# A change to a kernel

A Trainium2 kernel in raw Bass. Each change is traced through the code before it is run; then its result is given, and at the end why.

## The inputs

From the reference program:

~~~python
D_MODEL = 2048
BATCH = 1
SEQ = 128
DEPTH = 2
DEC_BATCH = 1
DEC_SEQ = 128
PAST_LEN = 128
GRID_W = 64
D_MIX = D_MODEL
HEAD_DIM = 128
N_HEADS = (D_MIX // 2) // HEAD_DIM
N_KV_HEADS = 2
GROUP = N_HEADS // N_KV_HEADS
D_ATTN = N_HEADS * HEAD_DIM
D_KV = N_KV_HEADS * HEAD_DIM
ROPE_THETA = 10000.0
Q_BLOCK = 128
D_CONV = D_MIX // 4
CONV_WIDTH = 3
D_RWKV = D_MIX // 4
RWKV_HEAD = 64
RWKV_HEADS = D_RWKV // RWKV_HEAD
DECAY_RANK = 32
A_RANK = 32
GATE_RANK = 96
D_RWKV_IN = 3 * D_RWKV + DECAY_RANK + A_RANK + GATE_RANK
D_IN = D_ATTN + 2 * D_KV + 3 * D_CONV + D_RWKV_IN
SPLIT_IN = [D_ATTN, D_ATTN + D_KV, D_ATTN + 2 * D_KV, D_ATTN + 2 * D_KV + D_CONV,
            D_ATTN + 2 * D_KV + 2 * D_CONV, D_ATTN + 2 * D_KV + 3 * D_CONV]
SPLIT_RWKV = [D_RWKV, 2 * D_RWKV, 3 * D_RWKV, 3 * D_RWKV + DECAY_RANK,
              3 * D_RWKV + DECAY_RANK + A_RANK]
D_FF = -(-(8 * D_MODEL) // (3 * 256)) * 256
N_MOD = 6
EPS = 1e-6
GN_EPS = 64e-5
def setup_inputs(seed: int = 0) -> dict:
    key = jax.random.key(seed)
    ks = jax.random.split(key, 32)
    def nrm(i, shape, scale):
        return jax.random.normal(ks[i], shape, jnp.float32) * scale
    L, D = DEPTH, D_MODEL
    return {
        'x_prompt': nrm(0, (BATCH, SEQ, D), 1.0),
        'x_sample': nrm(1, (DEC_BATCH, DEC_SEQ, D), 1.0),
        'cache_k': nrm(2, (DEC_BATCH, L, PAST_LEN, N_KV_HEADS, HEAD_DIM), 1.0),
        'cache_v': nrm(3, (DEC_BATCH, L, PAST_LEN, N_KV_HEADS, HEAD_DIM), 1.0),
        'state_rwkv': nrm(4, (DEC_BATCH, L, 2, RWKV_HEADS, RWKV_HEAD, RWKV_HEAD), 0.1),
        'c': nrm(5, (DEC_BATCH, D), 1.0),
        'c_ctx': nrm(6, (D,), 1.0),
        'w_ada': nrm(7, (L, D, N_MOD * D), D ** -0.5),
        'b_ada': nrm(8, (L, N_MOD * D), 0.01),
        'norm_g': 1.0 + nrm(9, (L, 4, D), 0.05),
        'w_in': nrm(10, (L, D, D_IN), D ** -0.5),
        'q_norm': 1.0 + nrm(11, (L, HEAD_DIM), 0.05),
        'k_norm': 1.0 + nrm(12, (L, HEAD_DIM), 0.05),
        'conv_w': nrm(13, (L, CONV_WIDTH, D_CONV), CONV_WIDTH ** -0.5),
        'rwkv_mu': 0.5 + nrm(14, (L, D_RWKV_IN), 0.1),
        'rwkv_w0': nrm(15, (L, 2, D_RWKV), 1.0),
        'rwkv_w_up': nrm(16, (L, 2, DECAY_RANK, D_RWKV), 0.1),
        'rwkv_a0': nrm(17, (L, 2, D_RWKV), 0.1),
        'rwkv_a_up': nrm(18, (L, 2, A_RANK, D_RWKV), 0.1),
        'rwkv_g_up': nrm(19, (L, GATE_RANK, D_RWKV), GATE_RANK ** -0.5),
        'rwkv_k_k': 0.85 + nrm(20, (L, D_RWKV), 0.02),
        'rwkv_k_a': 1.0 + nrm(21, (L, D_RWKV), 0.02),
        'rwkv_r_k': nrm(22, (L, RWKV_HEADS, RWKV_HEAD), 0.1),
        'rwkv_ln_g': 1.0 + nrm(23, (L, D_RWKV), 0.05),
        'rwkv_ln_b': nrm(24, (L, D_RWKV), 0.01),
        'w_out': nrm(25, (L, D_MIX, D), D_MIX ** -0.5),
        'w_gate': nrm(26, (L, D, D_FF), D ** -0.5),
        'w_up': nrm(27, (L, D, D_FF), D ** -0.5),
        'w_down': nrm(28, (L, D_FF, D), D_FF ** -0.5),
    }
def setup_inputs(seed=0):
    import zlib
    import numpy as np
    out = dict(_drawn_inputs(seed))
    spreads = {}
    factors = {'state_rwkv': 8.0, 'q_norm': 8.0, 'rwkv_ln_g': 6.694, 'rwkv_ln_b': 54.455}
    for name, (base, spread) in spreads.items():
        noise = np.random.default_rng([zlib.crc32(name.encode()), seed]).standard_normal(out[name].shape)
        drawn = base * np.exp(spread * noise) if base else spread * noise
        out[name] = __import__('jax').numpy.asarray(drawn.astype(out[name].dtype))
    for name, factor in factors.items():
        out[name] = (out[name] * factor).astype(out[name].dtype)
    return out
~~~

## The kernel

This version passes the check below. Parts that the changes do not touch are left out, as marked.

~~~python
from contextlib import ExitStack
import numpy as np
import concourse.bass as bass
from concourse import mybir
F32 = mybir.dt.float32
F32R = mybir.dt.float32r
U32 = mybir.dt.uint32
ALU = mybir.AluOpType
ACT = mybir.ActivationFunctionType
AX = mybir.AxisListType.X
P = 128
LAYERS = 2
# ... lines 13 to 20 left out
D_RW = 512
RW_HEADS, RH = 8, 64
FT = D_RW // P
OFF_CONV = D_ATT
OFF_RW = OFF_CONV + 3 * D_CONV
RANK, GATE_RANK = 32, 96
# ... lines 27 to 47 left out
ADA_EARLY = 8
FFN_CHUNKS = 3 * CPT
C_ID, C_BO, C_BM, C_LV = 0, 128, 256, 384
C_I2 = C_LV + LEVELS * HALF
C_TRI = C_I2 + HALF
C_COS = C_TRI + 2 * 256
C_SIN = C_COS + P
C_SELT = C_SIN + P
C_ONE = C_SELT + 2
C_HALF = C_ONE + P
C_ALL = C_HALF + 1
COL_MU, COL_W0, COL_A0, COL_KK, COL_KA, COL_RK, COL_LG, COL_LB, COL_CV = 0, 14, 22, 30, 34, 38, 42, 46, 50
ROWS_P = 62
# ... lines 61 to 67 stand in the diff
S_LAYER = S_FFN + FF_TILES * 6
def constants():
    c = np.zeros((P, C_ALL), np.float32)
    i = np.arange(P)
    same = lambda b: (i[:, None] // b == i[None, :] // b).astype(np.float32)
    c[:, C_ID:C_ID + P] = np.eye(P)
    c[:, C_BO:C_BO + P] = same(RH)
    c[:, C_BM:C_BM + P] = same(RH) / RH
    for n in range(LEVELS):
        both = same(1 << n) - same(2 << n)
        c[:, C_LV + n * HALF:C_LV + (n + 1) * HALF] = np.concatenate([both[:HALF, :HALF]] * 2)
    c[:, C_I2:C_I2 + HALF] = np.concatenate([np.eye(HALF)] * 2)
    s, t = i[:, None], i[None, :]
# ... lines 81 to 97 left out
def hybrid_trunk(nc, A, O):
    ctx = ExitStack()
    with ctx:
        def sb(name, shape, dt=F32, at=ctx):
            return at.enter_context(nc.sbuf_tensor(name, shape, dt))
        def sem(name):
            return ctx.enter_context(nc.semaphore(name))
# ... lines 105 to 112 left out
        col = sb("col", [P, COLS])
        muh = sb("muh", [P, 14])
        omu = sb("omu", [P, 14])
        oka = sb("oka", [P, 4])
        wla = sb("wla", [64, 2, D_RW])
        wg = sb("wg", [GATE_RANK, D_RW])
# ... lines 119 to 121 left out
        s0all = sb("s0all", [P, 2, FT, RH])
# ... lines 123 to 128 left out
        bank = [ctx.enter_context(nc.psum_tensor(f"bank{i}", [P, NW], F32)) for i in range(8)]
# ... lines 130 to 147 left out
        with ExitStack() as ph:
            uT = sb("uT", [P, 14, 2, 130], F32, ph)
            with ExitStack() as ph2:
                tmp3 = sb("tmp3", [P, 3, 2, P], F32, ph2)
                rkv = sb("rkv", [P, 3, 2, P], F32, ph2)
                kk = sb("kk", [P, 2, P], F32, ph2)
                ksq = sb("ksq", [P, 2, P], F32, ph2)
# ... lines 155 to 157 left out
                wS = sb("wS", [64, 2, P], F32, ph2)
                gS = sb("gS", [GATE_RANK, P], F32, ph2)
# ... lines 160 to 196 left out
        CT = tmp3[:].rearrange("p n g t -> p (n g t)")[:, 0:8 * HALF].rearrange("p (d s t) -> p d s t", d=2, s=4)
        U = ga[:].rearrange("p d g t -> p (d g t)").rearrange("p (d s t) -> p d s t", d=2, s=4)
        Rs = sa_[:, 2:4].rearrange("p d g t -> p (d g) t")
        SA = be[:].rearrange("p d g t -> p (d g) t")
        bgt = cs[:].rearrange("p d g t -> p (d g t)")[:, 0:4 * P].rearrange("p (d n j) -> p d n j", d=2, n=2)
        passed = sem("passed")
        con_in, c_in, x_in = sem("con_in"), sem("c_in"), sem("x_in")
        cs_done = sem("cs_done")
        raw_full = [sem(f"raw_full{n}") for n in range(SLOTS)]
        hi_ready, lo_ready = sem("hi_ready"), sem("lo_ready")
        chunk_used = sem("chunk_used")
        rows_out, ada_post = sem("rows_out"), sem("ada_post")
        evac_v, evac_s = sem("evac_v"), sem("evac_s")
# ... lines 210 to 216 stand in the diff
        rg_m, rg_T = sem("rg_m"), sem("rg_T")
        rr_v, rp_T = sem("rr_v"), sem("rp_T")
        ac_v, rw_S1, rw_S1s, rw_W2, rw_R2 = (sem(n) for n in ("ac_v", "rw_S1", "rw_S1s", "rw_W2", "rw_R2"))
        cv_T, cv_ch, cv_z, cv_m, cv_out = sem("cv_T"), sem("cv_ch"), sem("cv_z"), sem("cv_m"), sem("cv_out")
        at_ms, at_rs, at_qk, at_T = sem("at_ms"), sem("at_rs"), sem("at_qk"), sem("at_T")
        at_ca, at_cv, at_S, at_mx = sem("at_ca"), sem("at_cv"), sem("at_S"), sem("at_mx")
        at_P, at_Pn, at_PT, at_pa, at_pv = sem("at_P"), sem("at_Pn"), sem("at_PT"), sem("at_pa"), sem("at_pv")
        at_O, at_oa, at_ov, kv_out = sem("at_O"), sem("at_oa"), sem("at_ov"), sem("kv_out")
        u_l, u_z = sem("u_l"), sem("u_z")
        u_T, u_a, u_v, mix_hi = sem("u_T"), sem("u_a"), sem("u_v"), sem("mix_hi")
        lr_mix, lr_act, ab_z = sem("lr_mix"), sem("lr_act"), sem("ab_z")
        rw_v, rw_sq, rw_nrm, rw_ns, rw_rs = sem("rw_v"), sem("rw_sq"), sem("rw_nrm"), sem("rw_ns"), sem("rw_rs")
        rw_stage, rw_lr, rw_sig, rw_aa = sem("rw_stage"), sem("rw_lr"), sem("rw_sig"), sem("rw_aa")
        rw_s0, rw_VS, rw_Vt, rw_c, rw_E = sem("rw_s0"), sem("rw_VS"), sem("rw_Vt"), sem("rw_c"), sem("rw_E")
        rw_kr, rw_A, rw_m, rw_S0s = sem("rw_kr"), sem("rw_A"), sem("rw_m"), sem("rw_S0s")
        rw_bo, rw_bon, rw_bg, rw_bgT, rw_bgs = sem("rw_bo"), sem("rw_bon"), sem("rw_bg"), sem("rw_bgT"), sem("rw_bgs")
        rw_mA = sem("rw_mA")
        rw_bv, rw_lo = sem("rw_bv"), sem("rw_lo")
        rw_R, rw_Rs, rw_SA, rw_SAs = sem("rw_R"), sem("rw_Rs"), sem("rw_SA"), sem("rw_SAs")
        lv_X0, lv_C, lv_U, lv_Us, lv_XM, lv_X = (sem(n) for n in ("lv_X0", "lv_C", "lv_U", "lv_Us", "lv_XM", "lv_X"))
        rw_Y, rw_ST, rw_y, rw_mean, rw_yc, rw_y2 = (sem(n) for n in ("rw_Y", "rw_ST", "rw_y", "rw_mean", "rw_yc", "rw_y2"))
        rw_var, rw_vs, rw_vr, rw_o, rw_hi = (sem(n) for n in ("rw_var", "rw_vs", "rw_vr", "rw_o", "rw_hi"))
        ST_v, st_out, y_out = sem("ST_v"), sem("st_out"), sem("y_out")
        ff_s, ff_g, ff_u, ff_T, ff_hi, ff_lo, dn_out = (sem(n) for n in (
# ... lines 241 to 252 left out
        def settle(eng):
            eng.sem_inc(passed, 1)
        def phase_end(eng, who, l, k):
            settle(eng)
# ... lines 257 to 260 left out
            settle(eng)
        class Steps:
            def __init__(self, eng, s, per):
                self.eng, self.s, self.per, self.n = eng, s, per, 0
            def start(self, it):
                self.base, self.n = it * self.per, 0
            def mark(self, ins):
                ins.then_inc(self.s, 1)
                self.n += 1
            def sync(self):
                self.eng.wait_ge(self.s, self.base + self.n)
            def step(self, ins):
                self.mark(ins)
                self.sync()
            def end(self):
                assert self.n == self.per, (self.n, self.per)
        def kept(eng, v):
            return v if isinstance(v, int) else eng.snap(v)
        def col1(c):
            return col[:, c:c + 1]
        def dyn(ap, start, size):
            return ap[:, bass.ds(start, size)]
        block = ctx.enter_context(nc.Block())
        @block.sync
        def _(sp):
# ... lines 286 to 293 left out
            def load_tile(q, w, n0, width=NW):
                for c in range(CPT):
                    load(q, c, w[:, 2 * c:2 * c + 2, bass.ds(n0, width)], width)
            def load_down(q, w, j):
                for c in range(2 * OUT_TILES):
                    n0 = (c // 2) * NW
                    load(q, c, w[:, bass.ds(j * 4 + 2 * (c % 2), 2), n0:n0 + NW])
# ... lines 301 to 337 left out
        def _(act):
            def hi(q, c0, c1, width=NW):
                for c in range(c0, c1):
                    act.wait_ge(raw_full[c % SLOTS], q * 8 + 16 * (c // SLOTS + 1))
                    act.wait_ge(chunk_used, q * 4 + (c + 1 + SLOTS - LEAD))
                    act.activation(hiW[:, c % LEAD, :, 0:width], rawW[:, c % SLOTS, :, 0:width],
                                   ACT.Copy).then_inc(hi_ready, 1)
            def tile_done(q):
                act.wait_ge(chunk_used, q * 4 + (CPT + SLOTS))
            def evac(q, out, b, width=NW):
                tile_done(q)
                act.activation(out, bank[b][:, 0:width], ACT.Copy).then_inc(evac_s, 1)
# ... lines 350 to 352 left out
            def norm(it, tf, sh):
                act.wait_ge(nt_m, it + 1)
                for b in range(8):
# ... lines 356 to 368 left out
                    act.activation(actH[:, 4 * kq:4 * kq + 4, g * P:(g + 1) * P],
                                   tf[:, b % 2].rearrange("p (k t) -> p k t", k=4), ACT.Copy).then_inc(nt_hi, 1)
            def parameters(l, part):
# ... lines 372 to 382 left out
                if part == 1:
                    for c, name in ((COL_KK, "rwkv_k_k"), (COL_KA, "rwkv_k_a"), (COL_LG, "rwkv_ln_g"), (COL_LB, "rwkv_ln_b")):
# ... lines 385 to 390 left out
                if part == 3:
                    tab(wla[0:32], A["rwkv_w_up"][l].rearrange("d r n -> r d n"))
                    tab(wla[32:64], A["rwkv_a_up"][l].rearrange("d r n -> r d n"))
                    tab(wg[:], A["rwkv_g_up"][l])
# ... lines 395 to 401 left out
            def win(l, i0, i1):
                qw, sw = l * Q_LAYER + Q_WIN, l * (WIN_TILES + OUT_TILES)
                for i in range(i0, i1):
# ... lines 405 to 408 left out
                    act.activation(hiW[:, i % LEAD, :, 0:width], rawW[:, i % SLOTS, :, 0:width],
                                   ACT.Copy).then_inc(hi_ready, 1)
                    if i >= CPT + LEAD - 1 and i % CPT == LEAD - 1:
                        win_out(l, t - 1)
            def win_out(l, t):
                n0, width = t * NW, WIN_LAST if t == WIN_TILES - 1 else NW
                act.wait_ge(chunk_used, (l * Q_LAYER + Q_WIN) * 4 + (t * CPT + CPT + SLOTS))
                act.activation(proj[:, 1, n0:n0 + width], bank[(1, 3)[t % 2]][:, 0:width], ACT.Copy).then_inc(evac_s, 1)
            def heads_in(l, g):
# ... lines 418 to 425 left out
                act.activation(qT[:, 0:4], bank[4][:].rearrange("p (h t) -> p h t", h=4), ACT.Copy).then_inc(at_ca, 1)
                act.wait_ge(at_T, it * 3 + 3)
                act.activation(kT[:, :, 0:nk].rearrange("p v (s t) -> p s v t", t=P),
                               bank[6][:, 0:2 * nk].rearrange("p (s v t) -> p s v t", v=2, t=P), ACT.Copy).then_inc(at_ca, 1)
# ... lines 430 to 438 left out
            def probs(l, g):
                it = l * 2 + g
                act.wait_ge(at_PT, it * 2 + 1)
                for k in range(g + 1):
                    e = act.activation(pT[:, k, 0:4], bank[4 + 2 * k][:].rearrange("p (h t) -> p h t", h=4), ACT.Copy)
                e.then_inc(at_pa, 1)
            def heads_out(l, g):
                act.wait_ge(at_O, (l * 2 + g) * 2 + 1)
                act.activation(mixF[:, 0:4, g * P:(g + 1) * P], bank[6][:].rearrange("p (h t) -> p h t", h=4),
                               ACT.Copy).then_inc(at_oa, 1)
            def conv(l):
                for g in range(2):
                    act.wait_ge(cv_T, l * 6 + (g + 1))
                    act.activation(chT[:, g], bank[4 + g][:].rearrange("p (f t) -> p f t", f=4), ACT.Copy).then_inc(cv_ch, 1)
            def turn_u(l, b):
                act.wait_ge(u_T, l * 7 + (2 * b + 1))
                act.activation(uT[:, 4 * b:4 * b + 4, 0, 1:129], bank[(6, 4)[b % 2]][:].rearrange("p (f t) -> p f t", f=4),
                               ACT.Copy).then_inc(u_a, 1)
            def turn_low(l):
                act.wait_ge(u_T, l * 7 + 7)
                act.activation(uT[0:64, 12, :, 1:129], bank[4][0:64, 0:256].rearrange("p (g t) -> p g t", g=2), ACT.Copy)
                act.activation(uT[0:GATE_RANK, 13, :, 1:129],
                               bank[4][0:GATE_RANK, 256:512].rearrange("p (g t) -> p g t", g=2), ACT.Copy).then_inc(u_l, 1)
            def rwkv(l):
# ... lines 463 to 473 stand in the diff
                        e = act.activation(sig[d], bank[1][:, d * 256:(d + 1) * 256], ACT.Sigmoid,
                                           bias=dyn(col, f + (COL_W0 + 4 * d), 1))
                    e.then_inc(rw_sig, 1)
                    for d in range(2):
                        e = act.activation(aa[d], bank[2][:, d * 256:(d + 1) * 256], ACT.Sigmoid,
                                           bias=dyn(col, f + (COL_A0 + 4 * d), 1))
                    e.then_inc(rw_aa, 1)
                    act.wait_ge(rw_ns, it + 1)
                    act.activation(ksq[:], nrm[:], ACT.Sqrt).then_inc(rw_rs, 1)
                    act.wait_ge(rw_VS, it + 1)
                    act.activation(Vt[:], bank[3][:, 0:256].rearrange("p (g c) -> p g c", g=2), ACT.Copy).then_inc(rw_Vt, 1)
                    act.wait_ge(rw_c, it + 1)
# ... lines 486 to 491 left out
                    part = bass.ds(f * 3, 3)
                    act.activation(actH[:, part], mixF[:, part], ACT.Copy).then_inc(mix_hi, 1)
                    act.wait_ge(rw_R, it + 1)
                    act.activation(Rs, bank[6][:].rearrange("p (n i) -> p n i", n=4), ACT.Copy).then_inc(rw_Rs, 1)
                    def levels(n, q, first=False):
                        for w in range(2):
                            for d in range(2):
                                if w or not first:
                                    act.wait_ge(lv_U, n + (2 * w + d + 3))
                                    act.activation(U[:, d], bank[d][:, 0:4 * HALF].rearrange("p (s t) -> p s t", s=4),
                                                   ACT.Copy).then_inc(lv_Us, 1)
                            if w == 0 and first:
                                act.wait_ge(rw_bgT, it + 1)
                                act.activation(bgt, bank[7][:].rearrange("p (d n j) -> p d n j", d=2, n=2),
                                               ACT.Copy).then_inc(rw_bgs, 1)
                    levels(it * (2 * LEVELS), qa + 2, first=True)
                    for v in range(1, LEVELS // 2):
                        levels(kept(act, it * (2 * LEVELS) + v * 4), kept(act, qa + 2 + v * 2))
                    for half, (done, said) in enumerate(((rw_S1, rw_S1s), (rw_SA, rw_SAs))):
                        act.wait_ge(done, it + 1)
                        for d in range(2):
                            hs = halves[d][half]
                            e = act.activation(SA[hs, 2 * d:2 * d + 2], bank[7][hs, 2 * d * P:(2 * d + 2) * P].rearrange(
                                "p (n i) -> p n i", n=2), ACT.Copy, scale=-1.0)
                        e.then_inc(said, 1)
                    act.wait_ge(rw_ST, it + 1)
                    act.activation(STs[:], bank[1][:, 0:2 * RH].rearrange("p (d j) -> p d j", d=2), ACT.Copy).then_inc(ST_v, 1)
                    act.wait_ge(ST_v, it + 1)
                    for d in range(2):
                        act.dma_start(O["new_rwkv"][0][l][d].rearrange("(f h) i j -> f (h i) j", h=2)[f],
# ... lines 522 to 527 stand in the diff
                    act.activation(yy[3], yy[2], ACT.Sqrt).then_inc(rw_vr, 1)
                    act.wait_ge(rw_o, it + 1)
                    act.activation(actH[:, bass.ds(f + 12, 1), :], yy[0].unsqueeze(1), ACT.Copy).then_inc(rw_hi, 1)
                    act.wait_ge(st_out, it * 32 + 32)
                    settle(act)
            def ffn(l):
                ql = l * Q_LAYER
                def gate(q, j):
                    tile_done(q)
                    for g in range(2):
                        act.activation(sg[:, g], bank[g][:], ACT.Sigmoid).then_inc(ff_s, 1)
                def turned(j):
                    for g in range(2):
                        act.wait_ge(ff_T, l * (2 * FF_TILES) + j * 2 + (g + 1))
                        act.activation(ffH[:, :, g * P:(g + 1) * P],
                                       bank[4 + g][:].rearrange("p (k t) -> p k t", k=4), ACT.Copy).then_inc(ff_hi, 1)
                def high(j, i0, i1):
                    for i in range(i0, i1):
# ... lines 546 to 549 left out
                        act.activation(hiW[:, i % LEAD], rawW[:, at % SLOTS], ACT.Copy).then_inc(hi_ready, 1)
# ... lines 551 to 581 left out
            act.activation(csv, bank[0][:, 0:2 * KT].rearrange("p (g k) -> p g k", g=2), ACT.Copy).then_inc(cs_done, 1)
# ... lines 583 to 642 left out
        def _(pool):
# ... lines 644 to 651 left out
            for l in range(LAYERS):
                pool.wait_ge(sq_in, l * 8 + 2)
                settle(pool)
                pool.tensor_scalar(ms, ss, 1.0 / D, EPS, ALU.mult, ALU.add).then_inc(ms_in, 1)
                stats(0, l)
                pool.wait_ge(rs_in, l * 4 + 1)
                settle(pool)
# ... lines 659 to 664 left out
                settle(pool)
                pool.memset(mT[:], 0.0).then_inc(cv_z, 1)
                pool.wait_ge(at_O, l * 4 + 4)
                settle(pool)
                pool.memset(uT[:, :, :, 0:1], 0.0)
                pool.memset(uT[:, :, :, 129:130], 0.0).then_inc(u_z, 1)
                pool.wait_ge(u_T, l * 7 + 7)
                settle(pool)
                pool.memset(AE[:], 0.0)
                pool.memset(BF[:], 0.0).then_inc(ab_z, 1)
                pool.wait_ge(ab_z, l + 1)
                settle(pool)
                for f in range(FT):
                    it = kept(pool, l * FT + f)
                    for h in range(2):
                        hs = slice(RH * h, RH * h + RH)
                        e = pool.tensor_copy(s0bd[hs, :, hs], s0all[hs, :, bass.ds(f, 1), :].rearrange("p d f j -> p (d f) j"))
                    e.then_inc(rw_s0, 1)
# ... lines 683 to 688 stand in the diff
                    for d in range(2):
                        pool.wait_ge(rw_mA, it * 2 + (d + 1))
                        for k, hs in enumerate(halves[0]):
                            settle(pool)
                            pool.tensor_copy(AC[hs, d], AE[hs, d, :, hs]).then_inc(ac_v, 1)
                            pool.wait_ge(ac_v, it * 4 + (2 * d + k + 1))
                    settle(pool)
                    for d in range(2):
                        pool.tensor_tensor(CT[:, d], AC[:, d],
                                           con[:, C_LV:C_LV + HALF].unsqueeze(1).broadcast_to([P, 4, HALF]),
                                           ALU.mult).then_inc(lv_C, 1)
                    pool.wait_ge(lv_C, it * (2 * LEVELS) + 2)
                    settle(pool)
                    for d in range(2):
                        e = pool.tensor_tensor(X[:, d, :, HALF:P], CT[:, d], unit, ALU.add)
                    e.then_inc(lv_X0, 1)
                    pool.wait_ge(lv_X0, it + 1)
                    settle(pool)
                    for v in range(1, LEVELS):
                        n = kept(pool, it * (2 * LEVELS) + v * 2)
                        for d in range(2):
                            pool.wait_ge(lv_U, n + (d + 1))
                            settle(pool)
                            pool.tensor_tensor(CT[:, d], AC[:, d],
                                               con[:, bass.ds(v * HALF + C_LV, HALF)].unsqueeze(1).broadcast_to([P, 4, HALF]),
                                               ALU.mult).then_inc(lv_C, 1)
                    pool.wait_ge(lv_C, it * (2 * LEVELS) + 2 * LEVELS)
                    settle(pool)
# ... lines 717 to 725 left out
        def _(pe):
# ... lines 727 to 880 left out
            def turn_low(l):
                evacuated(l, 9)
                pe.wait_ge(u_a, l * 3 + 2)
                settle(pe)
                for g in range(2):
                    c = OFF_RW + 12 * P
                    pe.transpose(bank[4][0:64, g * P:(g + 1) * P], proj[:, g, c:c + 64], ident)
                    e = pe.transpose(bank[4][0:GATE_RANK, 256 + g * P:256 + (g + 1) * P], proj[:, g, c + 64:c + 160], ident)
                e.then_inc(u_T, 1)
            def rwkv(l):
                pe.wait_ge(u_v, l * 3 + 3)
                settle(pe)
                for f in range(FT):
                    it = kept(pe, l * FT + f)
                    qa = kept(pe, l * Q_LAYER + Q_ADA2 + f * 8)
                    flat = lambda t: t.rearrange("p g t -> p (g t)")
# ... lines 897 to 902 stand in the diff
                        mm(bank[2][:, d * 256:(d + 1) * 256], wS[32:64, d], flat(xwa[32:64]))
                    mm(bank[6][:, 0:256], gS[:], flat(xg[:])).then_inc(rw_lr, 1)
                    pe.wait_ge(rw_sq, it + 1)
                    mm(bank[0][:, 0:256], blk1, flat(ksq[:])).then_inc(rw_nrm, 1)
                    pe.wait_ge(rw_v, it + 1)
                    pe.wait_ge(rw_s0, it + 2)
                    for g in range(2):
                        pe.transpose(bank[3][:, g * P:(g + 1) * P], rkv[:, 2, g], ident)
                    for d in range(2):
                        e = pe.transpose(bank[3][:, 256 + d * P:256 + (d + 1) * P], s0bd[:, d], ident)
                    e.then_inc(rw_VS, 1)
                    pe.wait_ge(rr_v, it * 4 + 1)
                    ada_chunks(qa + 2, 0, 6, 7)
                    pe.wait_ge(rw_sig, it + 1)
                    for d in range(2):
                        pe.wait_ge(rw_kr, it * 2 + (d + 1))
                        if d == 1:
                            pe.wait_ge(rw_Vt, it + 1)
                            pe.wait_ge(rw_S0s, it + 1)
                        for m, left in enumerate((be, ga)):
                            if d == 1 and m == 1:
                                pe.wait_ge(rw_mA, it * 2 + 1)
                                settle(pe)
                            for g in range(2):
                                for h in range(2):
                                    hs = slice(RH * h, RH * h + RH)
                                    e = mm(bank[AB_BANK[d][m][h]][:, g * 256:(g + 1) * 256], left[hs, d, g],
# ... lines 930 to 937 stand in the diff
                                mm(bank[6][:, n * P:(n + 1) * P], KR[:, d, g, 0], S0s[:, d], True, False)
                            for h in range(2):
                                e = mm(bank[6][:, n * P + h * RH:n * P + (h + 1) * RH], BF[:, d, 2 * g + h, 0:P],
                                       Vt[:, g, h * RH:(h + 1) * RH], g == 0, True)
                    e.then_inc(rw_R, 1)
                    pe.wait_ge(rw_bo, it + 1)
                    mm(bank[3][:, 0:256], blk1, flat(nrm[:])).then_inc(rw_bon, 1)
                    pe.wait_ge(rw_bv, it + 1)
                    settle(pe)
                    def levels(n, m, v, first=False):
                        for w in range(2):
                            for d in range(2):
                                pe.wait_ge(lv_C, n + (2 * w + d + 1))
                                pe.wait_ge(lv_X, n + (2 * w + d + 1))
                                settle(pe)
# ... lines 953 to 958 left out
                            for d in range(2):
# ... lines 960 to 962 left out
                                settle(pe)
# ... lines 964 to 985 left out
                    for half, (ready, done) in enumerate(((rw_Rs, rw_S1), (rw_R2, rw_SA))):
                        pe.wait_ge(ready, it + 1)
                        settle(pe)
# ... lines 989 to 996 left out
                        if half == 0:
# ... lines 998 to 1000 left out
                            settle(pe)
# ... lines 1002 to 1020 left out
                    e.then_inc(rw_Y, 1)
# ... lines 1022 to 1119 left out
            for l in range(LAYERS):
# ... lines 1121 to 1125 left out
                settle(pe)
# ... lines 1127 to 1161 left out
                pe.wait_ge(ST_v, (l + 1) * FT)
                for i in range(4):
                    free(l, WIN_TILES + i)
                    if i == 1:
                        pe.wait_ge(rw_vs, (l + 1) * FT)
                    gemm(sl + (S_WOUT + i * 2), (0, 1) if i % 2 == 0 else (2, 3), mixed=(l + 1) * FT + 1)
                phase_end(pe, "pe", l, 1)
                residual(l * 2, 2)
                phase_end(pe, "pe", l, 2)
                norm(l * 2 + 1, xs)
                ffn(l)
                phase_end(pe, "pe", l, 3)
                residual(l * 2 + 1, 5)
                phase_end(pe, "pe", l, 4)
        @block.vector
# ... lines 1177 to 1182 stand in the diff
                    dve.wait_ge(hi_ready, s * 4 + (c + 1))
                    slot = c % SLOTS
                    TT(loW[:, slot, :, 0:width], rawW[:, slot, :, 0:width], hiW[:, c % LEAD, :, 0:width].bitcast(F32),
                       ALU.subtract).then_inc(lo_ready, 1)
            def tile_done(q):
                dve.wait_ge(chunk_used, q * 4 + (CPT + SLOTS))
            def evac(q, out, b, width=NW):
                tile_done(q)
                dve.tensor_copy(out, bank[b][:, 0:width]).then_inc(evac_v, 1)
            mod = modT[:].rearrange("p m k g -> p (m k g)")
            def ada(q, i, a):
                for t in range(2):
# ... lines 1195 to 1197 left out
                for t in range(2):
                    dve.wait_ge(ada_post, a + (t + 1))
                    dve.tensor_copy(mod[:, bass.ds(i * 16 + 8 * t, 8)], bank[4 + t][:, 0:8])
            def scaled(it, xs):
                dve.wait_ge(sq_in, it * 4 + 2)
                TS(ms, ss, 1.0 / D, EPS, ALU.mult, ALU.add).then_inc(ms_in, 1)
                dve.wait_ge(rs_in, it * 2 + 1)
                for g in range(2):
                    TS(xs[:, g], x[:, g], rstd[:, g:g + 1], None, ALU.mult).then_inc(xs_in, 1)
            def norm(it, tf, sh, ng):
                bias = lambda p: col[:, COL_B + p * KT:COL_B + (p + 1) * KT].unsqueeze(2).broadcast_to([P, KT, 2])
                S.step(TT(modT[:, sh], modT[:, sh], bias(sh), ALU.add))
                S.step(TT(modT[:, sh + 1], modT[:, sh + 1], bias(sh + 1), ALU.add))
                S.step(TS(modT[:, sh + 1], modT[:, sh + 1], 1.0, None, ALU.add))
                TT(modT[:, sh + 1], modT[:, sh + 1],
                   col[:, COL_NG + ng * KT:COL_NG + (ng + 1) * KT].unsqueeze(2).broadcast_to([P, KT, 2]), ALU.mult).then_inc(nt_m, 1)
# ... lines 1214 to 1220 left out
                for b in range(0, 8, 2):
# ... lines 1222 to 1225 left out
                    for j in range(4):
                        k = 4 * kq + j
                        e = TS(tf[:, 0, j * P:(j + 1) * P], bank[4 + b % 4][:, j * P:(j + 1) * P],
                               modT[:, sh + 1, k, 0:1], modT[:, sh, k, 0:1], ALU.mult, ALU.add)
# ... lines 1230 to 1232 left out
            def residual(it, part, ng):
                cols = lambda c: col[:, c:c + KT].unsqueeze(2).broadcast_to([P, KT, 2])
                S.step(TT(modT[:, part], modT[:, part], cols(COL_B + part * KT), ALU.add))
                TT(modT[:, part], modT[:, part], cols(COL_NG + ng * KT), ALU.mult).then_inc(rg_m, 1)
                dve.wait_ge(sq_in, it * 4 + 4)
                TS(ms, ss, 1.0 / D, EPS, ALU.mult, ALU.add).then_inc(ms_in, 1)
                dve.wait_ge(rs_in, it * 2 + 2)
                for g in range(2):
                    for n in range(4):
                        c = slice(n * NW, (n + 1) * NW)
                        dve.wait_ge(rg_T, it * 8 + (4 * g + n + 1))
                        S.mark(STT(xs[:, g, c], o[:, g, c], rstd[:, g:g + 1], bank[4 * g + n][:], ALU.mult, ALU.mult))
                    S.sync()
                    S.mark(TT(x[:, g], x[:, g], xs[:, g], ALU.add))
# ... lines 1247 to 1262 left out
            def head_squares(l):
                dve.wait_ge(evac_v, l * (WIN_TILES + OUT_TILES) + 5)
                dve.wait_ge(evac_s, l * (WIN_TILES + OUT_TILES) + 5)
                for g in range(2):
                    S.mark(TT((qc, qs)[g], raw_heads(g), raw_heads(g), ALU.mult))
                win(l, 28, 29)
                S.sync()
                for g in range(2):
                    S.mark(dve.tensor_reduce(qst[:, 64 + 10 * g:74 + 10 * g], (qc, qs)[g], AX, ALU.add))
                S.sync()
                TS(qst[:, 84:104], qst[:, 64:84], 1.0 / HD, EPS, ALU.mult, ALU.add).then_inc(at_ms, 1)
                win(l, 29, 31)
            def head_rows(l, g):
# ... lines 1276 to 1280 left out
                S.step(TT(qk[:], raw_heads(g), per_head(qst[:, 104 + 10 * g:114 + 10 * g], 10, HD), ALU.mult))
            def head_gains(l, g):
                S.mark(TT(qk[:, 0:NH], qk[:, 0:NH], qkw[:, 0:1].broadcast_to([P, NH, HD]), ALU.mult))
                return TT(qk[:, NH:], qk[:, NH:], qkw[:, 1:2].broadcast_to([P, NKV, HD]), ALU.mult)
            def rope_parts(l):
                table = lambda c: con[:, c:c + HD].unsqueeze(1).broadcast_to([P, 10, HD])
                S.mark(TT(qc, qk[:], table(C_COS), ALU.mult))
                for b in range(2):
                    part = lambda t, b: t.rearrange("p h (a b c) -> p h a b c", a=2, b=2)[:, :, :, b]
                    sin = con[:, C_SIN:C_SIN + HD].rearrange("p (a b c) -> p a b c", a=2, b=2)[:, :, b]
                    S.mark(TT(part(qs, b), part(qk[:], 1 - b), sin.unsqueeze(1).broadcast_to([P, 10, 2, 32]), ALU.mult))
            def rope_sum(l):
                S.sync()
                TT(qk[:], qc, qs, ALU.add).then_inc(at_qk, 1)
# ... lines 1295 to 1297 left out
            def maxima(l, g):
                nk = P if g == 0 else 2 * P
                per = NW // nk
                for b in range(NH // per):
                    dve.wait_ge(at_S, l * 6 + 2 * g + (b + 1))
                    S.mark(dve.tensor_reduce(qst[:, 30 + per * b:30 + per * (b + 1)],
                                             bank[4 + b][:].rearrange("p (h s) -> p h s", h=per), AX, ALU.max))
                S.sync()
                TS(qst[:, 40:48], qst[:, 30:38], -SCALE, None, ALU.mult).then_inc(at_mx, 1)
            def sums(l, g):
                nk = P if g == 0 else 2 * P
                dve.wait_ge(at_P, l * 2 + (g + 1))
                S.step(dve.reciprocal(qst[:, 56:64], qst[:, 48:56]))
# ... lines 1311 to 1320 left out
            def conv(l):
# ... lines 1322 to 1328 left out
                for f in range(4):
                    S.mark(TS(cv[:, f], mT[:, f, :, 0:128], col1(COL_CV + f), None, ALU.mult))
                win(l, 54, 55)
                for w in (1, 2):
                    S.sync()
                    for f in range(4):
                        S.mark(STT(cv[:, f], mT[:, f, :, w:w + 128], col1(COL_CV + 4 * w + f), cv[:, f], ALU.mult, ALU.add))
                    win(l, 54 + w, 55 + w)
                S.sync()
                for g in range(2):
                    dve.wait_ge(cv_T, l * 6 + (5 + g))
                    TT(mixF[:, 8:12, g * P:(g + 1) * P], cv[:, :, g], bank[4 + g][:].rearrange("p (f t) -> p f t", f=4),
                       ALU.mult).then_inc(cv_out, 1)
            def turn_u(l, b):
# ... lines 1343 to 1348 stand in the diff
                dve.wait_ge(u_a, l * 3 + 3)
                lr = ((12, 64, xwa), (13, GATE_RANK, xg))
                for n, (k, w, out) in enumerate(lr):
                    S.mark(TT(tmp3[0:w, n], uT[0:w, k, :, 0:128], uT[0:w, k, :, 2:130], ALU.add))
                S.sync()
                for n, (k, w, out) in enumerate(lr):
                    S.mark(TS(tmp3[0:w, n], tmp3[0:w, n], muh[0:w, k:k + 1], None, ALU.mult))
                S.sync()
                for n, (k, w, out) in enumerate(lr):
                    e = STT(out[:], uT[0:w, k, :, 1:129], omu[0:w, k:k + 1], tmp3[0:w, n], ALU.mult, ALU.add)
                e.then_inc(lr_mix, 1)
                dve.wait_ge(lr_mix, l + 1)
                settle(dve)
                flat = lambda t: t.rearrange("p g t -> p (g t)")
                for f in range(FT):
# ... lines 1364 to 1384 stand in the diff
                    dve.wait_ge(rw_sig, it + 1)
                    for d in range(2):
                        for g in range(2):
                            R.mark(dve.tensor_tensor_scan(cs[:, d, g, 1:129], ones, sig[d][:, g * P:(g + 1) * P], 0.0,
                                                          ALU.mult, ALU.add))
                    dve.wait_ge(rw_nrm, it + 1)
                    TS(flat(nrm[:]), bank[0][:, 0:256], KK_EPS, None, ALU.add).then_inc(rw_ns, 1)
                    R.sync()
                    mid = cs[:, :, :, 64:65].rearrange("p d g o -> p d (g o)")
                    TS(amid[:, 0:4].rearrange("p (d g) -> p d g", d=2), mid, ALPHA, None, ALU.mult)
                    TS(amid[:, 4:8].rearrange("p (d g) -> p d g", d=2), mid, -ALPHA, None, ALU.mult).then_inc(rw_c, 1)
                    dve.wait_ge(rw_aa, it + 1)
                    for d in range(2):
                        R.mark(TS(flat(kd[:, d]), aa[d], dyn(col, f + COL_KA, 1), dyn(oka, f, 1), ALU.mult, ALU.add))
                    R.mark(dve.tensor_copy(flat(gT[:]), bank[6][:, 0:256]))
                    R.sync()
                    for d in range(2):
                        R.mark(TT(kd[:, d], kd[:, d], k_, ALU.mult))
                    dve.wait_ge(rw_rs, it + 1)
                    R.step(dve.reciprocal(ksq[:], ksq[:]))
                    R.step(TT(kk[:], kk[:], ksq[:], ALU.mult))
                    for d in range(2):
                        R.mark(TT(flat(be[:, d]), flat(kk[:]), aa[d], ALU.mult))
                    R.sync()
                    dve.wait_ge(rw_E, it + 1)
                    for d in range(2):
                        Ei, Ex, Ev = ((E1[:, d, :, 1:129], E1[:, d, :, 0:128], E2[:, d, :, 1:129]) if d == 0 else
                                      (E2[:, d, :, 0:128], E2[:, d, :, 1:129], E1[:, d, :, 0:128]))
                        TT(KR[:, d, :, 0], kk[:], Ex, ALU.mult)
# ... lines 1414 to 1417 left out
                    for d, mid in ((0, E2[:, 0, 1, 0:1]), (1, E1[:, 1, 1, 128:129])):
                        e = TS(S0s[:, d], bank[3][:, 256 + d * P:256 + (d + 1) * P], mid, None, ALU.mult)
                    e.then_inc(rw_S0s, 1)
                    for d in range(2):
# ... lines 1422 to 1425 left out
                        settle(dve)
                        for m, (dst, done) in enumerate(((AE, rw_mA), (BF, rw_m))):
# ... lines 1428 to 1431 left out
                    part = bass.ds(f * 3, 3)
                    dve.wait_ge(mix_hi, it + 1)
                    TT(actL[:, part], mixF[:, part], actH[:, part].bitcast(F32), ALU.subtract)
                    R.mark(TT(nrm[:], kd[:, 0], kd[:, 1], ALU.add))
                    R.step(TS(ksq[:], r_, dyn(col, f + COL_RK, 1), None, ALU.mult))
                    TT(nrm[:], nrm[:], ksq[:], ALU.mult).then_inc(rw_bo, 1)
                    for d, end in ((0, E1[:, 0, 0, 128:129]), (1, E2[:, 1, 0, 0:1])):
                        TS(bg0[:, d, 0], be[:, d, 0], end, None, ALU.mult)
                        e = TS(bg0[:, d, 1], ga[:, d, 0], end, None, ALU.mult)
# ... lines 1441 to 1445 left out
                    def levels(n, m, v, first=False):
                        for w in range(2):
                            for d in range(2):
                                if w == 0 and first:
                                    dve.wait_ge(lv_U, n + (d + 3))
                                    TT(X[:, d, :, 0:HALF], X[:, d, :, 0:HALF],
                                       bank[d][:, 0:4 * HALF].rearrange("p (s t) -> p s t", s=4), ALU.add).then_inc(lv_X, 1)
                                else:
                                    dve.wait_ge(lv_XM, m + (2 * w + d - 1))
                                    TT(X[:, d], X[:, d], bank[2 + d][:].rearrange("p (s t) -> p s t", s=4),
                                       ALU.add).then_inc(lv_X, 1)
                            if w == 0 and v < 2:
                                dve.wait_ge(rp_T, it * 4 + v + 1)
                                dve.tensor_copy(mod[:, bass.ds(f * 32 + v * 8 + 64, 8)], bank[5][:, 0:8])
                    for v in range(LEVELS // 2):
# ... lines 1461 to 1466 stand in the diff
                        e = TT(Rs[two, 2 * d:2 * d + 2], Rs[two, 2 * d:2 * d + 2],
                               bank[6][two, 2 * d * P:(2 * d + 2) * P].rearrange("p (n i) -> p n i", n=2), ALU.add)
# ... lines 1469 to 1474 stand in the diff
                    dve.wait_ge(rw_y, it + 1)
                    dve.wait_ge(rw_mean, it + 1)
                    TT(y0, y0, bank[2][:, 0:256], ALU.subtract).then_inc(rw_yc, 1)
                    tile_done(qa + 6)
                    dve.tensor_copy(rows3[:, 1], bank[3][:]).then_inc(rr_v, 1)
                    if f == FT - 1:
                        lo(l * S_LAYER + S_WOUT, 0, 2)
                    dve.wait_ge(rw_yc, it + 1)
                    dve.wait_ge(rw_var, it + 1)
                    TS(y2, bank[2][:, 256:512], GN_EPS, None, ALU.add).then_inc(rw_vs, 1)
                    dve.wait_ge(rw_vr, it + 1)
                    R.step(dve.reciprocal(y3, y3))
                    R.step(TT(y0, y0, y3, ALU.mult))
                    R.step(TS(y0, y0, dyn(col, f + COL_LG, 1), dyn(col, f + COL_LB, 1), ALU.mult, ALU.add))
                    R.step(TT(y0, y0, flat(nrm[:]), ALU.add))
                    TT(y0, y0, flat(gT[:]), ALU.mult).then_inc(rw_o, 1)
                    dve.wait_ge(rw_hi, it + 1)
                    TT(actL[:, bass.ds(f + 12, 1)], y0.unsqueeze(1), actH[:, bass.ds(f + 12, 1)].bitcast(F32),
                       ALU.subtract).then_inc(rw_lo, 1)
                    dve.wait_ge(rp_T, it * 4 + 4)
                    dve.tensor_copy(mod[:, bass.ds(f * 32 + 88, 8)], bank[5][:, 0:8])
                    R.end()
            def ffn(l):
# ... lines 1498 to 1516 left out
                def add_down(n):
                    for g in range(2):
                        out = o[:, g, n * NW:(n + 1) * NW]
                        e = TT(out, out, bank[(0 if n % 2 == 0 else 4) + g][:], ALU.add)
# ... lines 1521 to 1595 left out
            for l in range(LAYERS):
# ... lines 1597 to 1603 left out
                S.step(dve.tensor_copy(col[:], bank[1][:, 0:COLS]))
                S.mark(TS(muh[:], col[:, COL_MU:COL_MU + 14], 0.5, None, ALU.mult))
                S.mark(TS(omu[:], col[:, COL_MU:COL_MU + 14], -1.0, 1.0, ALU.mult, ALU.add))
                S.step(TS(oka[:], col[:, COL_KA:COL_KA + 4], -1.0, 1.0, ALU.mult, ALU.add))
# ... lines 1608 to 1622 left out
                S.step(head_gains(l, 1))
# ... lines 1624 to 1671 left out
                S.end()
# ... lines 1673 to 1691 left out
~~~

## The check

Each version is built for the chip and then run in the instruction-level simulator with its race detector on. The run must end, and the outputs must be finite and agree with the reference within bounds. A version can fail by a data race, a semaphore race, a deadlock, NaN or inf, wrong values, a read of memory that it has not written, or a refusal by the build. The simulator fills memory that was never written with NaN and refuses most reads of bytes that still belong to an earlier tile.

## Change 1, to the kernel above

~~~diff
--- before.py
+++ after.py
@@ -61,7 +61,7 @@
 COL_NG = ROWS_P
 COL_B = COL_NG + 4 * KT
 COLS = COL_B + 6 * KT
-VSTEPS, FSTEPS = 68, 27
+VSTEPS, FSTEPS, MSTEPS = 68, 20, 7
 BARS = 5
 S_WOUT = WIN_TILES * 2
 S_FFN = S_WOUT + OUT_TILES * 2
@@ -210,7 +210,7 @@
         par_rows, par_tabs = sem("par_rows"), sem("par_tabs")
         prm_zero, cols_T = sem("prm_zero"), sem("cols_T")
         end_pe, end_act, end_dve, end_pool = sem("end_pe"), sem("end_act"), sem("end_dve"), sem("end_pool")
-        vsteps, fsteps = sem("vsteps"), sem("fsteps")
+        vsteps, fsteps, msteps = sem("vsteps"), sem("fsteps"), sem("msteps")
         sq_in, ms_in, rs_in, xs_in = sem("sq_in"), sem("ms_in"), sem("rs_in"), sem("xs_in")
         nt_T, nt_f, nt_hi, nt_lo = sem("nt_T"), sem("nt_f"), sem("nt_hi"), sem("nt_lo")
         nt_m, nt_fa = sem("nt_m"), sem("nt_fa")
@@ -463,11 +463,14 @@
                 act.wait_ge(lr_mix, l + 1)
                 act.activation(xwa[0:32], xwa[0:32], ACT.Tanh)
                 act.activation(xg[:], xg[:], ACT.Sigmoid).then_inc(lr_act, 1)
+                def stage(f):
+                    act.activation(wS[:], wla[:, :, f * P:(f + 1) * P], ACT.Copy)
+                    act.activation(gS[:], wg[:, f * P:(f + 1) * P], ACT.Copy).then_inc(rw_stage, 1)
                 for f in range(FT):
                     it = kept(act, l * FT + f)
                     qa = kept(act, l * Q_LAYER + Q_ADA2 + f * 8)
-                    act.activation(wS[:], wla[:, :, bass.ds(f * P, P)], ACT.Copy)
-                    act.activation(gS[:], wg[:, bass.ds(f * P, P)], ACT.Copy).then_inc(rw_stage, 1)
+                    if f == 0:
+                        stage(0)
                     act.wait_ge(rw_lo, it + 1)
                     act.wait_ge(rw_lr, it + 1)
                     for d in range(2):
@@ -522,6 +525,8 @@
                                       STs[:, d]).then_inc(st_out, 16)
                     if f == FT - 1:
                         hi(l * Q_LAYER + Q_WOUT, 0, 2)
+                    else:
+                        stage(f + 1)
                     act.wait_ge(rw_yc, it + 1)
                     act.activation(yy[1], yy[0], ACT.Square).then_inc(rw_y2, 1)
                     act.wait_ge(rw_vs, it + 1)
@@ -683,6 +688,8 @@
                     pool.wait_ge(rw_s0, it + 2)
                     unit = con[:, C_I2:C_I2 + HALF].unsqueeze(1).broadcast_to([P, 4, HALF])
                     pool.wait_ge(rw_v, it + 1)
+                    if f:
+                        pool.wait_ge(rw_Y, it)
                     settle(pool)
                     for d in range(2):
                         pool.tensor_copy(X[:, d, :, 0:HALF], unit)
@@ -897,6 +904,8 @@
                     ada_chunks(qa, 0, 8, 7)
                     pe.wait_ge(lr_act, l + 1)
                     pe.wait_ge(rw_stage, it + 1)
+                    if f:
+                        pe.wait_ge(rw_vs, it)
                     settle(pe)
                     for d in range(2):
                         mm(bank[1][:, d * 256:(d + 1) * 256], wS[0:32, d], flat(xwa[0:32]))
@@ -930,8 +939,9 @@
                                            KR[hs, d, g].rearrange("p a t -> p (a t)"))
                         e.then_inc(rw_A, 1)
                     ada_chunks(qa + 2, 6, 8, 7)
-                    pe.wait_ge(rw_m, it * 2 + 2)
-                    for d in range(2):
+                    for d in range(2):
+                        pe.wait_ge(rw_m, it * 2 + d + 1)
+                        settle(pe)
                         for g in range(2):
                             n = 2 * d + g
                             if g == 1:
@@ -1177,6 +1187,7 @@
         def _(dve):
             S = Steps(dve, vsteps, VSTEPS)
             R = Steps(dve, fsteps, FSTEPS)
+            M = Steps(dve, msteps, MSTEPS)
             TT, TS, STT = dve.tensor_tensor, dve.tensor_scalar, dve.scalar_tensor_tensor
             def lo(s, c0, c1, width=NW):
                 for c in range(c0, c1):
@@ -1343,6 +1354,24 @@
                 dve.wait_ge(u_T, l * 7 + (2 * b + 2))
                 dve.tensor_copy(uT[:, 4 * b:4 * b + 4, 1, 1:129],
                                 bank[(6, 4)[b % 2] + 1][:].rearrange("p (f t) -> p f t", f=4)).then_inc(u_v, 1)
+            def mix_sums(l, f):
+                M.start(l * FT + f)
+                for n in range(3):
+                    a = uT[:, f + 4 * n:f + 4 * n + 1]
+                    M.mark(TT(tmp3[:, n:n + 1], a[:, :, :, 0:128], a[:, :, :, 2:130], ALU.add))
+                M.sync()
+                for n in range(3):
+                    M.mark(TS(tmp3[:, n], tmp3[:, n], muh[:, f + 4 * n:f + 4 * n + 1], None, ALU.mult))
+            def mix_out(l, f):
+                M.sync()
+                for n in range(3):
+                    a = uT[:, f + 4 * n:f + 4 * n + 1, :, 1:129].rearrange("p f g t -> p (f g) t")
+                    e = STT(rkv[:, n], a, omu[:, f + 4 * n:f + 4 * n + 1], tmp3[:, n], ALU.mult, ALU.add)
+                e.then_inc(rw_v, 1)
+                dve.wait_ge(rw_v, l * FT + f + 1)
+                M.step(TS(kk[:], rkv[:, 1], col[:, f + COL_KK:f + COL_KK + 1], None, ALU.mult))
+                TT(ksq[:], kk[:], kk[:], ALU.mult).then_inc(rw_sq, 1)
+                M.end()
             def rwkv(l):
                 dve.wait_ge(u_l, l + 1)
                 dve.wait_ge(u_z, l + 1)
@@ -1364,21 +1393,10 @@
                     it = kept(dve, l * FT + f)
                     qa = kept(dve, l * Q_LAYER + Q_ADA2 + f * 8)
                     R.start(it)
-                    for n in range(3):
-                        a = uT[:, bass.ds(f + 4 * n, 1)]
-                        R.mark(TT(tmp3[:, n:n + 1], a[:, :, :, 0:128], a[:, :, :, 2:130], ALU.add))
-                    R.sync()
-                    for n in range(3):
-                        R.mark(TS(tmp3[:, n], tmp3[:, n], dyn(muh, f + 4 * n, 1), None, ALU.mult))
-                    R.sync()
-                    for n in range(3):
-                        a = uT[:, bass.ds(f + 4 * n, 1), :, 1:129].rearrange("p f g t -> p (f g) t")
-                        e = STT(rkv[:, n], a, dyn(omu, f + 4 * n, 1), tmp3[:, n], ALU.mult, ALU.add)
-                    e.then_inc(rw_v, 1)
-                    dve.wait_ge(rw_v, it + 1)
+                    if f == 0:
+                        mix_sums(l, 0)
+                        mix_out(l, 0)
                     r_, k_, v_ = (rkv[:, n] for n in range(3))
-                    R.step(TS(kk[:], k_, dyn(col, f + COL_KK, 1), None, ALU.mult))
-                    TT(ksq[:], kk[:], kk[:], ALU.mult).then_inc(rw_sq, 1)
                     tile_done(qa)
                     dve.tensor_copy(rows3[:, 0], bank[7][:]).then_inc(rr_v, 1)
                     R.mark(dve.memset(cs[:, :, :, 0:1], 0.0))
@@ -1461,6 +1479,8 @@
                         levels(it * (2 * LEVELS) + v * 4, it * (2 * LEVELS - 2) + v * 4, v, first=v == 0)
                     tile_done(qa + 4)
                     dve.tensor_copy(rows3[:, 0], bank[4][:]).then_inc(rr_v, 1)
+                    if f + 1 < FT:
+                        mix_sums(l, f + 1)
                     dve.wait_ge(rw_W2, it + 1)
                     for d in range(2):
                         two = halves[d][1]
@@ -1469,6 +1489,8 @@
                     e.then_inc(rw_R2, 1)
                     dve.wait_ge(rp_T, it * 4 + 3)
                     dve.tensor_copy(mod[:, bass.ds(f * 32 + 80, 8)], bank[5][:, 0:8])
+                    if f + 1 < FT:
+                        mix_out(l, f + 1)
                     y0, y1, y2, y3 = yy
                     dve.wait_ge(rw_Y, it + 1)
                     dve.tensor_copy(y0, bank[0][:, 0:256]).then_inc(rw_y, 1)
~~~

### Trace

1. Hunks in order.
- Constants and semaphores: `FSTEPS` goes from 27 to 20; `MSTEPS = 7` and `msteps` are added.
- ScalarE: `stage(f)` writes `wS` and `gS`; it runs at `f == 0`, then inside trip f for f+1, after the `new_rwkv` DMAs.
- Pool: `if f: pool.wait_ge(rw_Y, it)` stands before the write of `X[:, d, :, 0:HALF]`.
- PE: `if f: pe.wait_ge(rw_vs, it)` stands before the matmuls into banks 1, 2, 6 and 0.
- PE: `rw_m` is awaited per d, with a `settle`, before the bank 6 products.
- VectorE: `M`, `mix_sums` and `mix_out` touch `tmp3`, `rkv`, `kk`, `ksq`, `rw_v`, `rw_sq`. The old block at the loop head goes. The sums for f+1 precede the `rw_W2` wait, and the rest precedes the `rw_Y` wait.

2. Step counts. The removed lines held 3 adds, 3 scalings and one `R.step`, so 7 marks, and 27 - 7 = 20. `mix_sums` makes 6 marks and `mix_out` one `M.step`, so `M.end()` sees 7. At l=0, f=0 the base is 0 and the waits are 3, 6, 7. At f=1 the base is 7, with waits 10, 13, 14. At l=1, f=3 the base is 49 and the last wait is 56. `mix_sums(f+1)` starts only after `M.end()` of f, and only VectorE marks `msteps`. The interleaved `R` marks use `fsteps`, so neither count meets the other's increments.

3. Calls and indices. Trip 0 calls both halves for 0 and then for 1. Trips 1 and 2 prepare 2 and 3; trip 3 fails `f + 1 < FT`. Hence `rw_v` and `rw_sq` rise four times a layer, to `l*FT + f + 1`, the values PE and Pool await. `uT[:, 11:12]` at f=3, n=2 gives [P,1,2,128] sums, matching `tmp3[:, 2:3]`. `muh`, `omu` and `col` slices are [P,1], legal per-partition scalars. The operands are SBUF fp32 starting at partition 0.

4. Does writing `tmp3` early hit `CT`? `CT` is its first 512 floats (8*HALF). Pool writes `CT` and counts `lv_C`; PE multiplies from it and counts `lv_U`; ScalarE copies U and counts `lv_Us`; VectorE then waits `lv_XM` for each d before `lv_X`. The last `levels` call leaves VectorE past both final `lv_XM` values, which follow the last U products. `mix_sums(f+1)` stands after that loop. PE's innards at lines 953 to 985 are left out, but the U product feeds XM and PE matmuls complete in program order. The Trainium skill, in TensorE: Matmul & The Clock Gate, states that order.

5. The other direction: Pool's first `CT` write of trip f+1 against `mix_out(f+1)` reading `tmp3`. Pool waits `rw_v, it + 1`, raised by the last STT, before any `CT` write. VectorE is a strict FIFO by the skill, so the two earlier STTs precede it. Ordered.

6. Pool's early pass through `rw_v`. That wait used to imply that trip f was over; now it can be met while PE still multiplies by `X` of f. Pool at f=1, l=0 waits `rw_Y >= 1`, counted once per trip, after the S1 and SA products that use X. At f=2 it waits 2. `pool.wait_ge(rw_Y, it)` puts the `X` overwrite after those products; whether they read the overwritten half, `0:HALF`, is not checked here. `s0bd` was copied earlier in the trip even before the change; Pool's `lv_U` waits of the preceding trip put it after PE's `rw_VS` transposes.

7. `rkv`, `kk` and `ksq` overwritten in trip f. PE's `rw_VS` precedes `rw_R` and everything through `rw_W2`, which VectorE awaited before `mix_out`. For `kk`, the last reads are the `KR` and `be` products. For `ksq`, PE read it before `rw_nrm`, ScalarE wrote it before `rw_rs`, and `TT(nrm[:], nrm[:], ksq[:], ...)` consumed it; all are awaited, the last through PE's `rw_bo` wait. After `mix_out` the trip reads `yy`, `nrm`, `gT`, `col`, `bank[2]` and `bank[3]`. The definition of `yy` is left out, so whether it shares bytes with these buffers cannot be read; the printed alias lines name only `tmp3`, `ga`, `sa_`, `be`, `cs`.

8. New read-after-write pairs. The scalings wait base + 3; the STTs wait base + 6; `kk` follows a wait on `rw_v`; the `ksq` product follows `M.step`. The skill warns that the DRAIN does not make a same-engine read-after-write safe, and each pair here has a semaphore.

9. PE runs ahead on `rw_sq`. In f+1 it writes `bank[0][:, 0:256]`, while VectorE in f still has to copy `bank[0]` to y0. The early `rw_sq` no longer covers that. PE now waits `rw_vs, it`: at f=1, l=0 the value 1. VectorE raises it after y0 from bank 0, y0 minus `bank[2]`, `rows3[:, 1]` from bank 3 and the variance from `bank[2][:, 256:512]`. All the reads finish first by FIFO. Bank 6 was read for `rw_R2` still earlier. Bank 1 was read by the `STs` copy; ScalarE waits `ST_v` before `stage(f+1)` raises `rw_stage`, which PE awaits.

10. `stage(f+1)` overwrites `wS` and `gS`. PE's reads in f complete at `rw_lr`, awaited by ScalarE near the head of trip f. The count is still one per f: 1, 2, 3, 4 in layer 0, with `it + 1` awaited. At f=3 the `hi` branch runs instead. The slices reach `3*P:4*P` = 384:512, within `wla` and `wg`. The sigmoids of f+1 still wait `rw_lo` first.

11. Split `rw_m`. `(BF, rw_m)` sits in the d loop, beside `rw_mA`, which is awaited as `it * 2 + (d + 1)`; so values 1 and 2 in the first trip, 3 and 4 next. For d=0 the products need `BF[:, 0]`, `KR[:, 0]`, `S0s[:, 0]`, `Vt`: the first by the new wait, the others by `rw_kr`, `rw_S0s` and `rw_Vt` in the AB loop above.

12. Could bank 6 still hold an AB result of d=1 when d=0's R products start? The old wait for both masks would have hidden that. `AB_BANK` lies in a part left out. PE's d=1, m=1 turn waits for `rw_mA` of d=0, which fits six banks with reuse, and seven remain beside bank 7, so bank 6 may be the one kept out. This stays unproven from the printed lines.

13. A cycle? PE f+1 waits `rw_vs` of f, which needs VectorE's `rw_yc`, PE's variance product in f, and tile qa+6; all belong to trip f on PE. Pool f+1 raises `rw_s0` before its `rw_Y` wait, and `rw_Y` of f needs nothing from Pool f+1. VectorE's inserted lines wait only on its own counts. No loop closes.

14. Weighing. No printed line gives a fault; each early signal has a replacing guard. The riskiest new access is PE's write of bank 0 in f+1 against the y0 copy, closed by `pe.wait_ge(rw_vs, it)`; next is `tmp3` over `CT`, closed by the final `lv_XM` waits. Remaining doubt is `AB_BANK` against bank 6 (a data race) and the unseen `yy`. The forecast is a pass.

Verdict before the run: it passes the check (chance of passing: 80 in 100).

### Result

The version passed the check. It also gave the right result on a Trainium2 chip.

## Why change 1 passed

A near version failed with a data race:

~~~text
PsumBankConflict: PSUM bank conflict (core 0): PE WRITE(bank2) and the earlier DVE READ(bank2) both use PSUM bank 2, partitions 0-31, and nothing orders them: the earlier instruction is DVE instruction #290 and engine PE is only synchronized with DVE instructions through #289.
Prior Instruction I-18327 : DVE TensorScalarPtr wait:S[rw_var]>=1 out=[dt.float32@sigaa_set+512:[[1024, 128], [1, 256]]] in=[dt.float32@bank2_set+256:[[512, 128], [1, 256]], 0.00064] op0=AluOpType.add reverse0=False op1=AluOpType.bypass reverse1=False apply_transpose=False is_tensor_scalar_addr=False is_scalar_tensor_tensor=False is_tensor_tensor_scan=False negate_second_output=False  update:S[rw_vs]++1
[cut]
~~~

From that version to this one:

~~~diff
--- before.py
+++ after.py
@@ -905,4 +905,6 @@
                     pe.wait_ge(lr_act, l + 1)
                     pe.wait_ge(rw_stage, it + 1)
+                    if f:
+                        pe.wait_ge(rw_vs, it)
                     settle(pe)
                     for d in range(2):
~~~

The easiest place to break is PE's start of trip f+1. Before the change ScalarE staged `wS` at the loop head, after the previous trip's `act.wait_ge(rw_vs, it + 1)` and square root; so `pe.wait_ge(rw_stage, it + 1)` also proved that VectorE had finished its variance read. Now `stage(f + 1)` runs before that wait, and `rw_v` and `rw_sq` come early too. PE could then reach `mm(bank[2][:, d * 256:(d + 1) * 256], ...)` while VectorE still runs `TS(y2, bank[2][:, 256:512], GN_EPS, None, ALU.add)`.

The line that keeps it right is `pe.wait_ge(rw_vs, it)` under `if f:`; `rw_vs` is raised by that very read.

The near version differs only by that wait. Its message names the pair's VectorE half, `DVE TensorScalarPtr` with input `bank2_set+256` and update `S[rw_vs]++1`, instruction #290, with PE synchronized only through #289. The PE instruction is cut off; the head matmul into `bank[2]` is the likely one. The rule comes from the message, and the PSUM page agrees: TensorE and VectorE may not touch one bank and quadrant together, even in disjoint columns. On a chip, the near version is not run.

The trace in hindsight. The forecast was right. Step 9 decided it, listing the variance read and `rw_vs`.

Step 14 is false: "The riskiest new access is PE's write of bank 0 in f+1 against the y0 copy". That copy precedes #290 on VectorE, and PE was synchronized through #289 without the new wait; the open read was `bank[2][:, 256:512]`. Step 7 is false in its list "reads `yy`, `nrm`, `gT`, `col`, `bank[2]` and `bank[3]`": the y0 copy also reads `bank[0]`, and a later copy `bank[5]`.

Step 9 is false in the same way where it says that PE writes `bank[0]` "while VectorE in f still has to copy `bank[0]` to y0": without the new wait PE was already ordered behind that copy. Steps 9 and 10 miss that the moved `rw_stage` carried the lost order. Step 12 guessed at left-out `AB_BANK`; the pass shows no race there in the simulator. The message puts `y2` in `sigaa_set`, answering step 7's doubt for that buffer.

To carry over. When a staging copy on one engine is moved earlier, list every wait that stood ahead of it and check which PSUM reads its semaphore had vouched for to PE; each must still be covered by some wait before PE rewrites the bank.
